# Reordering the tail of the input projection and the start of attention: unit sequence, latent order, and the head-0 prologue on PE, ACT and DVE

A Trainium2 kernel in raw Bass, reviewed for correctness before it was run.

## The reference

~~~python
import math
import jax, jax.numpy as jnp
from jax import lax
import numpy as np
D_MODEL = 1024
BATCH = 1
SEQ = 1024
DEPTH = 2
ATTN_WIDTH = D_MODEL // 2
CONV_CHANNELS = D_MODEL - ATTN_WIDTH
V_HEAD_DIM = 64
N_HEADS = ATTN_WIDTH // V_HEAD_DIM
QK_NOPE_DIM = 64
QK_ROPE_DIM = 32
QK_HEAD_DIM = QK_NOPE_DIM + QK_ROPE_DIM
Q_LORA_RANK = 384
KV_LORA_RANK = 256
CONV_GROUPS = 8
CONV_KERNEL = 3
D_FF = 4 * D_MODEL
PLE_DIM = 256
ROPE_THETA = 10000.0
Q_BLOCK = 128
EPS = 1e-6
IN_SPLITS = (Q_LORA_RANK, KV_LORA_RANK, QK_ROPE_DIM, CONV_CHANNELS, CONV_CHANNELS, CONV_CHANNELS)
IN_WIDTH = sum(IN_SPLITS)
kernel_name = "hybrid_mla_shortconv_sandwich_encoder"
def rms_norm(x, g):
    xf = x.astype(jnp.float32)
    y = xf * lax.rsqrt(jnp.mean(xf * xf, axis=-1, keepdims=True) + EPS)
    return (y * g.astype(jnp.float32)).astype(x.dtype)
def group_rms_norm(x, g, n_groups):
    b, s, w = x.shape
    y = rms_norm(x.reshape(b, s, n_groups, w // n_groups), g.reshape(n_groups, w // n_groups))
    return y.reshape(b, s, w)
def rope_tables(seq):
    inv_freq = 1.0 / (ROPE_THETA ** (jnp.arange(0, QK_ROPE_DIM, 2, dtype=jnp.float32) / QK_ROPE_DIM))
    ang = jnp.arange(seq, dtype=jnp.float32)[:, None] * inv_freq[None, :]
    return jnp.cos(ang), jnp.sin(ang)
def apply_rope(x, cos, sin):
    half = QK_ROPE_DIM // 2
    c = cos.astype(x.dtype)
    s = sin.astype(x.dtype)
    x1, x2 = x[..., :half], x[..., half:]
    return jnp.concatenate([x1 * c - x2 * s, x2 * c + x1 * s], axis=-1)
def latent_attention(q_nope, q_rope, k_nope, k_rope, v):
    b, s, h, _ = q_nope.shape
    nb = s // Q_BLOCK
    qn = q_nope.reshape(b, nb, Q_BLOCK, h, QK_NOPE_DIM).transpose(1, 0, 2, 3, 4)
    qr = q_rope.reshape(b, nb, Q_BLOCK, h, QK_ROPE_DIM).transpose(1, 0, 2, 3, 4)
    scale = 1.0 / math.sqrt(QK_HEAD_DIM)
    def one_block(args):
        qn_b, qr_b = args
        sc = (jnp.einsum('bqhd,bkhd->bhqk', qn_b, k_nope, preferred_element_type=jnp.float32)
              + jnp.einsum('bqhr,bkr->bhqk', qr_b, k_rope, preferred_element_type=jnp.float32))
        w = jax.nn.softmax(sc * scale, axis=-1)
        return jnp.einsum('bhqk,bkhd->bqhd', w.astype(v.dtype), v)
    o = lax.map(one_block, (qn, qr))
    return o.transpose(1, 0, 2, 3, 4).reshape(b, s, h * V_HEAD_DIM)
def short_conv(u, w):
    return lax.conv_general_dilated(
        u, w[:, None, :].astype(u.dtype), window_strides=(1,), padding=((1, 1),),
        dimension_numbers=('NWC', 'WIO', 'NWC'), feature_group_count=u.shape[-1])
def setup_inputs(seed: int = 0) -> dict:
    key = jax.random.key(seed)
    ks = jax.random.split(key, 24)
    f32 = jnp.float32
    def w(k, shape, fan_in):
        return jax.random.normal(k, shape, f32) * (fan_in ** -0.5)
    def gain(k, dim):
        return 1.0 + 0.02 * jax.random.normal(k, (DEPTH, dim), f32)
    return {
        "x": jax.random.normal(ks[0], (BATCH, SEQ, D_MODEL), f32),
        "p": jax.random.normal(ks[1], (DEPTH, BATCH, SEQ, PLE_DIM), f32),
        "g_pre_mix": gain(ks[2], D_MODEL),
        "w_in": w(ks[3], (DEPTH, D_MODEL, IN_WIDTH), D_MODEL),
        "g_q_a": gain(ks[4], Q_LORA_RANK),
        "w_q_b": w(ks[5], (DEPTH, Q_LORA_RANK, N_HEADS * QK_HEAD_DIM), Q_LORA_RANK),
        "g_kv_a": gain(ks[6], KV_LORA_RANK),
        "w_kv_b": w(ks[7], (DEPTH, KV_LORA_RANK, N_HEADS * (QK_NOPE_DIM + V_HEAD_DIM)), KV_LORA_RANK),
        "w_conv": w(ks[8], (DEPTH, CONV_KERNEL, CONV_CHANNELS), CONV_KERNEL),
        "g_attn_out": gain(ks[9], ATTN_WIDTH),
        "g_conv_out": gain(ks[10], CONV_CHANNELS),
        "w_out": w(ks[11], (DEPTH, ATTN_WIDTH + CONV_CHANNELS, D_MODEL), ATTN_WIDTH + CONV_CHANNELS),
        "g_post_mix": gain(ks[12], D_MODEL),
        "g_pre_mlp": gain(ks[13], D_MODEL),
        "w_mlp_up": w(ks[14], (DEPTH, D_MODEL, D_FF), D_MODEL),
        "w_mlp_down": w(ks[15], (DEPTH, D_FF, D_MODEL), D_FF),
        "g_post_mlp": gain(ks[16], D_MODEL),
        "g_pre_ple": gain(ks[17], D_MODEL),
        "w_ple_gate": w(ks[18], (DEPTH, D_MODEL, D_MODEL), D_MODEL),
        "w_ple_proj": w(ks[19], (DEPTH, PLE_DIM, D_MODEL), PLE_DIM),
        "g_post_ple": gain(ks[20], D_MODEL),
    }
def reference(x, p, g_pre_mix, w_in, g_q_a, w_q_b, g_kv_a, w_kv_b, w_conv, g_attn_out,
              g_conv_out, w_out, g_post_mix, g_pre_mlp, w_mlp_up, w_mlp_down, g_post_mlp,
              g_pre_ple, w_ple_gate, w_ple_proj, g_post_ple):
    b, s, _ = x.shape
    cos, sin = rope_tables(s)
    split_at = list(np.cumsum(IN_SPLITS)[:-1])
    for i in range(DEPTH):
        h = rms_norm(x, g_pre_mix[i])
        z = h @ w_in[i]
        z_qa, z_kva, z_kr, gate_b, gate_c, conv_in = jnp.split(z, split_at, axis=-1)
        q = (rms_norm(z_qa, g_q_a[i]) @ w_q_b[i]).reshape(b, s, N_HEADS, QK_HEAD_DIM)
        q_nope = q[..., :QK_NOPE_DIM]
        q_rope = apply_rope(q[..., QK_NOPE_DIM:], cos[:, None, :], sin[:, None, :])
        kv = (rms_norm(z_kva, g_kv_a[i]) @ w_kv_b[i]).reshape(b, s, N_HEADS, QK_NOPE_DIM + V_HEAD_DIM)
        k_nope = kv[..., :QK_NOPE_DIM]
        v = kv[..., QK_NOPE_DIM:]
        k_rope = apply_rope(z_kr, cos, sin)
        attn = latent_attention(q_nope, q_rope, k_nope, k_rope, v)
        conv = gate_b * short_conv(gate_c * conv_in, w_conv[i])
        mix = jnp.concatenate([group_rms_norm(attn, g_attn_out[i], N_HEADS),
                               group_rms_norm(conv, g_conv_out[i], CONV_GROUPS)], axis=-1)
        x = x + rms_norm(mix @ w_out[i], g_post_mix[i])
        hm = rms_norm(x, g_pre_mlp[i])
        f = jnp.square(jax.nn.relu(hm @ w_mlp_up[i])) @ w_mlp_down[i]
        x = x + rms_norm(f, g_post_mlp[i])
        gate = jax.nn.sigmoid(rms_norm(x, g_pre_ple[i]) @ w_ple_gate[i])
        e = p[i] @ w_ple_proj[i]
        x = x + rms_norm(gate * e, g_post_ple[i])
    return x
_drawn_inputs = setup_inputs
def setup_inputs(seed=0):
    import zlib
    import numpy as np
    out = dict(_drawn_inputs(seed))
    spreads = {}
    factors = {'g_q_a': 5.512,
     'g_kv_a': 3.125,
     'g_attn_out': 4.783,
     'g_conv_out': 5.129,
     'g_post_mix': 3.526,
     'g_pre_mlp': 3.687,
     'g_post_mlp': 4.165,
     'g_pre_ple': 8.0,
     'g_post_ple': 4.534}
    for name, (base, spread) in spreads.items():
        noise = np.random.default_rng([zlib.crc32(name.encode()), seed]).standard_normal(out[name].shape)
        drawn = base * np.exp(spread * noise) if base else spread * noise
        out[name] = __import__('jax').numpy.asarray(drawn.astype(out[name].dtype))
    for name, factor in factors.items():
        out[name] = (out[name] * factor).astype(out[name].dtype)
    return out
~~~

## The kernel before

This version passed the check below.

Parts that the change does not touch are left out, as marked.

~~~python
import math
from contextlib import ExitStack
import concourse.bass as bass
import numpy as np
from concourse import mybir
DEPTH, SEQ, D = 2, 1024, 1024
P = 128
HALF = 512
DC = D // P
HEADS, NOPE, ROPE, V_DIM = 8, 64, 32, 64
QK = NOPE + ROPE
Q_RANK, KV_RANK = 384, 256
QC, KVC = Q_RANK // P, KV_RANK // P
CONV = 512
D_FF = 4096
PLE = 256
EPS = 1e-6
UNIT = 1024
SLOTS = 4
RAW = 2
PAIRS = HEADS // 2
IN_UNITS = QC + KVC + 1 + 3 * (CONV // P)
OUT_UNITS = DC
GROUPS = D_FF // (2 * P)
MLP_UNITS = 4 * GROUPS
E_UNITS = 2
GATE_UNITS = DC
UNITS = IN_UNITS + OUT_UNITS + MLP_UNITS + E_UNITS + GATE_UNITS
OUT_ROW, MLP_ROW = IN_UNITS, IN_UNITS + OUT_UNITS
E_ROW, GATE_ROW = UNITS - GATE_UNITS - E_UNITS, UNITS - GATE_UNITS
HEAD_UNIT = 5 * P
STAGES = HEADS
STEPS = SEQ // P
ITEMS = 2 * GROUPS
MIX_STORED = 16 * 2 * (CONV // P + 2 * HEADS)
IN_KIND = ([("q", c) for c in range(QC)] + [("kv", c) for c in range(KVC)]
           + [(k, j) for j in range(3) for k in ("C", "u", "B")] + [("kr", 0), ("C", 3), ("u", 3), ("B", 3)])
IN_SEQ = [0, 1, 2, 3, 4, 5, 6, 7, 0, 1, 2, 3] + list(range(8, IN_UNITS))
OUT_SEQ = list(range(DC)) + [0, 1]
O_AT = len(IN_SEQ)
M_AT = O_AT + len(OUT_SEQ)
U_LEAD, D_LEAD = (M_AT, M_AT + 2), (M_AT + 4, M_AT + 6)
M_LOOP = M_AT + 8
M_END = M_LOOP + 4 * (GROUPS - 2)
U_LAST, D_LAST = (M_END, M_END + 2), (M_END + 4, M_END + 6)
PLE_AT = M_END + 8
PLE_SEQ = [("e", 0), ("p", 0), ("e", 1)] + [("gate", m) for m in range(5)] + [("e", 0), ("p", 1), ("e", 1)]
PLE_SEQ += [("gate", m) for m in (5, 6, 7, 0, 1, 2, 3)]
LOADS = PLE_AT + len(PLE_SEQ)
G_SHIFT = PLE_AT + 11
E_OF = [(PLE_AT, PLE_AT + 2), (PLE_AT + 8, PLE_AT + 10)]
P_OF = [PLE_AT + 1, PLE_AT + 9]
HEAD_SLOT = O_AT % SLOTS
# ... lines 54 to 71 left out
IN_BLOCKS = [range(a, min(a + SLOTS, O_AT)) for a in range(0, O_AT, SLOTS)]
IN_OUTS = [(w, 0) for w in range(8)] + [(w, 1) for w in range(4, 12)]
IN_OUTS += [(w, t) for b in IN_BLOCKS[3:] for t in range(2) for w in b]
OUT_OUTS = [(m, 0) for m in range(4)] + [(2, 1), (3, 1)] + [(m, t) for t in range(2) for m in range(4, 8)] + [(0, 1), (1, 1)]
OUT_UNIT = [O_AT + m for m, t in OUT_OUTS[:14]] + [O_AT + 8, O_AT + 9]
GATE_OUTS = [(m, 0) for m in range(DC)] + [(m, 1) for m in (4, 5, 6, 7, 0, 1, 2, 3)]
GATE_UNIT = [PLE_AT + 3 + n for n in range(5)] + [G_SHIFT + n for n in range(3)]
GATE_UNIT += [PLE_AT + 7] + [G_SHIFT + n for n in range(3)] + [G_SHIFT + 3 + n for n in range(4)]
PLE_OUTS = [("e", m) for m in range(8)] + [("gate", n) for n in range(5)] + [("e", 8 + m) for m in range(8)]
PLE_OUTS += [("gate", n) for n in range(5, 16)]
MERGED = [(0, 1, 2), (3, 4, 5), (6, 7)]
BY_ACT = ("C", "B")
BY_DVE = ("q", "kv", "kr")
def outputs_of(kinds, n):
    return sum(kind_of(w)[0] in kinds for w, _ in IN_OUTS[:n])
CHUNKS = CONV // P
MULT_AT = [15, 22, 29, 35]
CSTAT_AT = [17, 24, 31]
CY_AT = [18, 25, 32]
CLO_AT = [19, 26, 33]
HEAD_AT = 31
LSQ_AT = [13, 13, 18, 19]
LSTAT_AT = [15, 17, 21, 23]
LF_AT = [16, 18, 22, 24]
LY_AT = [17, 19, 23, 25]
LATENTS = [(c, t) for t in range(2) for c in (3, 4)] + [(c, t) for t in range(2) for c in (0, 1, 2)]
LORA = [range(QC), range(QC, QC + KVC)]
SPLIT_AT = {n: SLOTS + n for n in range(4)}
SPLIT_AT.update({n: n for n in range(8, 16)})
SPLIT_AT.update({20: 16, 21: 17, 22: 18, 23: 19, 28: 20, 29: 21})
IN_BANK = [n if n < 6 else (n - 2) % 4 for n in range(len(IN_OUTS))]
IN_CHUNKS = {0: (0,), 1: (1, 2), 2: (3, 4), 3: (5, 6), 4: (7,)}
def chunks(k, t, *cs):
    return [("chunk", k, t, c) for c in cs]
def splits(*ws):
    return [("split", w) for w in ws]
def hidden(q, *outs):
    return [("hidden", q, i) for i in outs]
# ... lines 110 to 113 left out
OUT_ORDER = [("out", 0)] + splits(O_AT + 4) + [("out", 1)] + splits(O_AT + 5) + [("out", 2), ("out", 3)]
# ... lines 115 to 118 left out
LEAD_ORDER = [("pre", 0, 0)] + hidden(0, 0) + splits(D_LEAD[0]) + hidden(0, 1) + splits(D_LEAD[0] + 1) + [("post", 0, 1)]
# ... lines 120 to 125 left out
LAST_ORDER = finish(0, *range(8)) + splits(U_LAST[1], U_LAST[1] + 1) + hidden(ITEMS - 2, 0) + [("post", 1, 0)] + chunks(1, 0, 0)
# ... lines 127 to 130 left out
PLE_ORDER = [("embed", 0, m) for m in range(4)] + [("post", 1, 1), ("embed", 0, 4)] + chunks(1, 1, 0) + splits(PLE_AT + 4)
# ... lines 132 to 175 left out
SQUARES = [(0, "pre", -1, 0, c) for c in range(DC)]
# ... lines 177 to 182 left out
SUMMED = {}
# ... lines 184 to 189 left out
ADDED = [e for e in SQUARES if not is_first(e)]
# ... lines 191 to 193 left out
G_Q, G_KV, G_ATT, G_CONV = 0, 3, 5, 9
G_POST = [13, 29, 45]
G_PRE = [21, 37, 53]
G_TAP = 61
G_FIRST = 73
G_ALL = 81
def encoder(nc, x_in, w_units, w_head, p_in, gains, table, consts, out):
    f32, f32r = mybir.dt.float32, mybir.dt.float32r
    ALU, ACT, AX = mybir.AluOpType, mybir.ActivationFunctionType, mybir.AxisListType
    SCALE = 1.0 / math.sqrt(QK)
    ctx = ExitStack()
    def sb(name, shape, dt, where=ctx):
        return where.enter_context(nc.sbuf_tensor(name, shape, dt))
    def sem(name):
        return ctx.enter_context(nc.semaphore(name))
    def dram(name, shape, dt):
        return nc.dram_tensor(name, shape, dt, kind="Internal").ap()
    def hs(t):
        return slice(t * HALF, (t + 1) * HALF)
    with ctx:
# ... lines 214 to 233 left out
        HA, HB = 5, 7
# ... lines 235 to 262 left out
        ps = ctx.enter_context(nc.psum_tensor("ps", [P, 8, HALF], f32))
# ... lines 264 to 369 left out
        NORMS = 3
# ... lines 371 to 374 left out
        UPS, DOWNS, ADDS = 2 * ITEMS, DC * (ITEMS - 2), DC * (ITEMS - 3)
# ... lines 376 to 409 left out
        gatt = gv[:, G_ATT:G_ATT + PAIRS]
        def head_unit(a, low):
            ring, held = ((wh, hh), (wl, hl))[low]
            return held[:, HB, 0:HEAD_UNIT].rearrange("p (k m) -> p k m", k=5) if a else ring[:, HEAD_SLOT, 0:5, :]
# ... lines 414 to 434 left out
        def _(sp):
# ... lines 436 to 465 left out
            for L in range(DEPTH):
# ... lines 467 to 517 left out
                def load_mix(c, done):
                    sp.dma_start(hh[:, c, :].bitcast(f32), mix_hi[c]).then_inc(done, 16)
                    sp.dma_start(hl[:, c, :].bitcast(f32), mix_lo[c]).then_inc(done, 16)
                sp.wait_ge(q_out, (L + 1) * 2 * HEADS)
                sp.wait_ge(mix_stored, L * MIX_STORED + MIX_STORED - 96)
# ... lines 523 to 558 left out
        def _(pe):
# ... lines 560 to 599 left out
            for L in range(DEPTH):
                R = pre_at(L, -1)
                def conv_stat(j, t):
                    pe.wait_ge(cv_sq, L * 8 + 2 * j + t + 1)
                    if j:
# ... lines 605 to 616 left out
                for n in range(0 if L else SLOTS, len(IN_OUTS) + 1):
                    if n < len(IN_OUTS):
# ... lines 619 to 632 left out
                        ready = pre_ready(R, t) if n in (0, 8) else None
                        unit_output(IN_BANK[n], slot_of(w), t, ready).then_inc(in_out, 1)
                        if n == 0:
                            post_stats(L - 1, 2, 1)
# ... lines 637 to 641 left out
                    for j in range(CHUNKS - 1):
                        if CSTAT_AT[j] == n:
                            conv_stat(j, 0)
                            conv_stat(j, 1)
                def keys_and_values(h, a, t, bank):
                    if t == 0:
                        pe.wait_ge(stage_lo, L * STAGES + h + 2)
# ... lines 649 to 651 left out
                    last.then_inc(kv_out, 1)
                def queries(h, a, t, bank):
                    for k in range(QC):
                        last = split_product(ps[:, bank, :], head_unit(a, 0)[:, k, :], head_unit(a, 1)[:, k, :],
                                             hh[:, k, hs(t)], hl[:, k, hs(t)], k == 0, k == QC - 1)
                    last.then_inc(q_out, 1)
                def values_by_token(h, a, t, bank):
                    pe.wait_ge(v_f, (L * HEADS + h) * 2 + 2)
                    for c in range(STEPS):
# ... lines 661 to 664 left out
                PIECES = {0: (keys_and_values, 0, 6), 1: (keys_and_values, 1, 6), 3: (values_by_token, 0, 5),
                          4: (queries, 0, 7), 5: (queries, 1, 7)}
                def scores(h, a, s):
                    if s % 4 == 0:
                        pe.wait_ge(q_lo, (L * HEADS + h) * 2 + s // 4 + 1)
# ... lines 670 to 683 left out
                def transposes(h, s, first, piece):
                    S = step(L, h, s)
# ... lines 686 to 697 left out
                def bank_free(h, s, first):
                    H = L * HEADS + h
# ... lines 700 to 724 left out
                def head(h, a, first=False, last=False):
                    for s in range(STEPS):
# ... lines 727 to 739 left out
                        if s >= 2:
                            H = L * HEADS + h
                            if s == 2 and last:
                                pe.wait_ge(o_ln, H * 2 - 1)
                            if s == 2 and not last:
                                pe.wait_ge(k_lo, H * 2 + 4)
                            if s == 6 and last:
                                pe.wait_ge(o_ln, H * 2)
                            if s == 6 and not last:
                                pe.wait_ge(q_f, H * 2 + 4)
                            values(h, a, (s - 2) // 2, s % 2)
                        elif not first:
                            values(h - 1, 1 - a, 3, s)
                pe.wait_ge(lr_lo, L * 10 + 2)
                keys_and_values(0, 0, 0, 0)
                pe.wait_ge(lr_lo, L * 10 + 4)
                keys_and_values(0, 0, 1, 1)
                pe.wait_ge(lr_lo, L * 10 + 7)
                queries(0, 0, 0, 2)
                conv_stat(CHUNKS - 1, 0)
                conv_stat(CHUNKS - 1, 1)
                values_by_token(0, 0, 0, 3)
                pe.wait_ge(lr_lo, L * 10 + 10)
                queries(0, 0, 1, 6)
                pe.wait_ge(v_ones, L * 2 + 2)
                scores(0, 0, 0)
                scores(0, 0, 1)
                head(0, 0, first=True)
                head(1, 1)
                with pe.Fori(1, PAIRS - 1) as j:
                    head(2 * j, 0)
                    head(2 * j + 1, 1)
                head(HEADS - 2, 0)
                head(HEADS - 1, 1, last=True)
                values(HEADS - 1, 1, 3, 0)
                values(HEADS - 1, 1, 3, 1)
                def mix_part(n, order, start, stop):
                    m, t = OUT_OUTS[n]
                    slot = slot_of(OUT_UNIT[n])
                    for i, k in enumerate(order):
                        last = split_product(ps[:, n % 4, :], wh[:, slot, k, :], wl[:, slot, k, :],
                                             hh[:, k, hs(t)], hl[:, k, hs(t)], start and i == 0, stop and i == len(order) - 1)
                    return last
                for n in range(4):
# ... lines 784 to 883 left out
                def ple_bank(v):
                    if v < 4:
                        pe.wait_ge(up_v, L * UPS + 2 * (ITEMS - 2) + v + 1)
                    else:
                        kind, n = PLE_OUTS[v - 4]
                        pe.wait_ge(e_copy if kind == "e" else gate_z, L * 16 + n + 1)
                    return v % 4
                def embed(t, ms):
# ... lines 892 to 921 left out
        def _(act):
            def table_of_exp_and_ln():
                nc.scalar.add_instruction(mybir.InstLoadActFuncSet(
                    name=nc.get_next_instruction_name(), act_func_set_id=6, ins=[], outs=[],
                    engine=mybir.EngineType.Activation))
            def copy(dst, src, **more):
                return nc.scalar.activation(dst, src, ACT.Copy, **more)
            def split_unit(L, w):
# ... lines 930 to 932 left out
                if L or w >= SLOTS:
                    act.wait_ge(*slot_free(L, w))
                copy(wh[:, slot_of(w), :, :].rearrange("p k m -> p (k m)"), raw[:, w % RAW, :]).then_inc(w_hi, 1)
            def split_loop(L, i, g):
                act.wait_ge(w_in[i % RAW], 32 * g + ((L * (LOADS // RAW) + (M_LOOP - 8 + i) // RAW) * 16 + 16))
                act.wait_ge(*loop_use(L, i, g - 1))
                copy(wh[:, (i + 1) % SLOTS, :, :].rearrange("p k m -> p (k m)"), raw[:, i % RAW, :]).then_inc(w_hi, 1)
            def split_stage(L, k, dst):
                act.wait_ge(stage_in, (L * STAGES + k) * 16 + 16)
                copy(dst, stage[:, 0:dst.shape[1]]).then_inc(stage_hi, 1)
            taken = []
            def square(e, src):
# ... lines 945 to 966 left out
            def pre_chunk(L, k, t, c):
# ... lines 968 to 970 left out
                else:
                    act.wait_ge(x_new, post_at(L, k) * 16 + t * 8 + c + 1)
                    if k == 2 and L + 1 == DEPTH:
                        return
                copy(hh[:, c, hs(t)], x[:, t, c, :], scale=gv[:, g_at + c:g_at + c + 1]).then_inc(pre_hi, 1)
                e = (0, "pre", -1, t, c) if L is None else (L + 1, "pre", -1, t, c) if k == 2 else (L, "pre", k, t, c)
                square(e, x[:, t, c, :])
# ... lines 978 to 986 left out
            for L in range(DEPTH):
# ... lines 988 to 990 left out
                for n in range(len(IN_OUTS)):
# ... lines 992 to 999 left out
                    if kind == "C":
                        act.wait_ge(in_out, L * 36 + n + 1)
                        if j:
                            act.wait_ge(u_raw, L * 8 + 2 * (j - 1) + t + 1)
                        copy(cc[:, hs(t)], ps[:, IN_BANK[n], :]).then_inc(in_act, 1)
                    if kind == "B":
                        act.wait_ge(in_out, L * 36 + n + 1)
                        if j >= 2:
                            act.wait_ge(cv_raw, L * 4 + j - 1)
                        copy(bb[:, j % 2, hs(t)], ps[:, IN_BANK[n], :]).then_inc(in_act, 1)
                    if n == 8:
                        factor(rpre[:, 1, :], 7, D, pre_stat, pre_ln, pre_r, pre_at(L, -1) * 2 + 2)
                    if kind == "kr":
                        act.wait_ge(kr_f, L * 2 + t + 1)
                        for a in range(2):
                            copy(kh[NOPE:P, a, hs(t)], kr[NOPE:P, :]).then_inc(kr_hi, 1)
                    for i in range(4):
                        if LF_AT[i] == n:
                            rank = KV_RANK if i % 2 else Q_RANK
                            factor(accy[:, i % 2, :], 6, rank, lr_stat, lr_ln, lr_r, L * 4 + i + 1)
                    for i in range(4):
                        if LSQ_AT[i] == n:
                            if i == 0:
                                act.wait_ge(in_dve, L * 12 + outputs_of(BY_DVE, 13))
                            if i >= 2:
                                act.wait_ge(lr_y, L * 10 + (3, 5)[i - 2])
                                act.wait_ge(in_dve, L * 12 + outputs_of(BY_DVE, 16))
                            for c in LORA[i % 2]:
                                square((L, "lora", i, i // 2, c), zr[:, c, hs(i // 2)])
                    for j in range(CHUNKS - 1):
                        if MULT_AT[j] + 1 == n:
                            for t2 in range(2):
                                act.wait_ge(cv_done, L * 8 + 2 * j + t2 + 1)
                                nc.scalar.activation(cvs[:, t2, :], cv[:, hs(t2)], ACT.Square).then_inc(cv_sq, 1)
                        if CSTAT_AT[j] + 1 == n:
                            for t2 in range(2):
                                factor(cvr[:, t2, :], 4 + t2, 64, cv_stat, cv_ln, cv_r, L * 8 + 2 * j + t2 + 1)
                        if CY_AT[j] + 1 == n:
                            if j:
                                act.wait_ge(mix_stored, L * MIX_STORED + 32 * j)
                            for t2 in range(2):
                                act.wait_ge(cv_y, L * 8 + 2 * j + t2 + 1)
                                copy(cyh[:, hs(t2)], cv[:, hs(t2)]).then_inc(cv_hi, 1)
                    if n == 0 and L:
                        post_factor(L - 1, 2, 1)
                    for c in IN_CHUNKS.get(n, ()):
                        pre_chunk(*((L - 1, 2) if L else (None, -1)), 1, c)
                    if n in SPLIT_AT:
                        split_unit(L, SPLIT_AT[n])
                    if n == HEAD_AT:
                        act.wait_ge(*last_use(L, O_AT - SLOTS))
                        split_head(L, 0, 0)
                def latents(a, b):
                    for c, t in LATENTS[a:b]:
                        copy(hh[:, c, hs(t)], zr[:, c, hs(t)]).then_inc(lr_hi, 1)
                def keys_and_values(h, a, t, bank):
                    H = L * HEADS + h
                    act.wait_ge(kv_out, H * 2 + t + 1)
                    copy(accy[:, t, :], ps[:, bank, :]).then_inc(v_f, 1)
                    copy(kh[0:NOPE, a, hs(t)], ps[0:NOPE, bank, :]).then_inc(k_hi, 1)
                def queries(h, a, t, bank):
                    act.wait_ge(q_f, (L * HEADS + h) * 2 + t + 1)
                    copy(hh[:, HA + a, hs(t)], (tmp, xacc)[t][:, :]).then_inc(q_hi, 1)
                def values_by_token(h, a, t, bank):
                    act.wait_ge(v_out, L * HEADS + h + 1)
                    copy(vh[:, :, 2 * a * V_DIM:(2 * a + 1) * V_DIM],
                         ps[:, bank, :].rearrange("p (c d) -> p c d", c=STEPS)).then_inc(v_hi, 1)
                PIECES = {0: (keys_and_values, 0, 6), 1: (keys_and_values, 1, 6), 3: (values_by_token, 0, 5),
                          4: (queries, 0, 7), 5: (queries, 1, 7)}
                def exponentials(h, s):
                    act.wait_ge(s_neg, step(L, h, s) + 1)
                    nc.scalar.activation(pr[:, s % 2, :], ps[:, 2 * (s % 2):2 * (s % 2) + 2, :].rearrange("p b n -> p (b n)"),
                                         ACT.Exp, bias=nm[:, s % 2:s % 2 + 1], scale=SCALE).then_inc(s_exp, 1)
                def high_of_transposed(h, s, first):
                    G = s // 2
# ... lines 1075 to 1082 left out
                def outputs(h, a, t):
                    O = (L * HEADS + h) * 2 + t
                    act.wait_ge(pv_out, 2 * O + 2)
                    act.wait_ge(o_lo, O + 1)
                    nc.scalar.activation(sq[:, 0, :], ps[:, 6 + t, :], ACT.Square).then_inc(o_sq, 1)
                    copy(of[rows(a), :], ps[rows(a), 6 + t, :]).then_inc(o_copy, 1)
                def output_factor(h, a, t):
                    factor(sq[rows(a), 1, :], 6 + t, V_DIM, o_var, o_ln, o_r, (L * HEADS + h) * 2 + t + 1, None, rows(a))
                def high_of_output(h, a, t):
                    O = (L * HEADS + h) * 2 + t
                    act.wait_ge(o_y, O + 1)
                    act.wait_ge(mix_stored, L * MIX_STORED + 128 + (h * 2 + t) * 32)
                    copy(yh[rows(a), :], of[rows(a), :]).then_inc(o_hi, 1)
                def head(h, a, first=False, last=False):
                    for s in range(STEPS):
# ... lines 1098 to 1117 left out
                                split_head(L, h + 2, a)
                            elif a == 1 and not last:
                                split_head(L, h + 2, a)
                            if last:
                                split_unit(L, O_AT + 1)
                        if s == 7:
                            output_factor(h, a, 0)
                            if last:
                                split_unit(L, O_AT + 2)
                                split_unit(L, O_AT + 3)
                        if last and s == 5:
                            split_unit(L, O_AT)
                act.wait_ge(in_out, L * 36 + 36)
                act.wait_ge(lr_y, L * 10 + 10)
                latents(0, 10)
                keys_and_values(0, 0, 0, 0)
                keys_and_values(0, 0, 1, 1)
                for t in range(2):
                    act.wait_ge(cv_done, L * 8 + 6 + t + 1)
                    nc.scalar.activation(cvs[:, t, :], cv[:, hs(t)], ACT.Square).then_inc(cv_sq, 1)
                queries(0, 0, 0, 2)
                for t in range(2):
                    factor(cvr[:, t, :], 4 + t, 64, cv_stat, cv_ln, cv_r, L * 8 + 6 + t + 1)
                act.wait_ge(mix_stored, L * MIX_STORED + 96)
                for t in range(2):
                    act.wait_ge(cv_y, L * 8 + 6 + t + 1)
                    copy(cyh[:, hs(t)], cv[:, hs(t)]).then_inc(cv_hi, 1)
                values_by_token(0, 0, 0, 3)
                queries(0, 0, 1, 6)
                split_head(L, 1, 1)
                exponentials(0, 0)
                head(0, 0, first=True)
                head(1, 1)
                with act.Fori(1, PAIRS - 1) as j:
                    head(2 * j, 0)
                    head(2 * j + 1, 1)
                head(HEADS - 2, 0)
                head(HEADS - 1, 1, last=True)
                high_of_output(HEADS - 1, 1, 0)
                outputs(HEADS - 1, 1, 1)
                output_factor(HEADS - 1, 1, 1)
                high_of_output(HEADS - 1, 1, 1)
                def items(order):
# ... lines 1161 to 1186 left out
                def mixed(n):
                    m, t = OUT_OUTS[n]
                    act.wait_ge(mix_out, L * 16 + n + 1)
                    if n == 0:
                        act.wait_ge(mix_stored, (L + 1) * MIX_STORED)
                    copy(facc[:, t, m, :], ps[:, n % 4, :]).then_inc(mix_copy, 1)
                    act.wait_ge(mix_copy, L * 16 + n + 1)
                    square((L, "post", 0, t, m), facc[:, t, m, :])
# ... lines 1195 to 1199 left out
                def down_first(m):
                    act.wait_ge(down_out, L * DOWNS + m + 1)
                    copy(facc[:, 0, m, :], ps[:, 4 + m % 3, :]).then_inc(down_copy, 1)
                def down_square(t, m):
                    act.wait_ge(down_add, L * ADDS + ADDS - (3, 1)[t] * DC + m + 1)
                    square((L, "post", 1, t, m), facc[:, t, m, :])
                def embedding(t, c):
                    n = t * 8 + c
                    act.wait_ge(e_out, L * 16 + n + 1)
                    copy(facc[:, t, c, :], ps[:, PLE_OUTS.index(("e", n)) % 4, :]).then_inc(e_copy, 1)
                def sigmoid(n):
                    act.wait_ge(gate_z, L * 16 + n + 1)
# ... lines 1212 to 1232 left out
        def _(dve):
            V = nc.vector
            def low(dst, whole, high):
                return V.tensor_tensor(dst, whole, high.bitcast(f32), ALU.subtract)
            def split_unit(L, w):
# ... lines 1238 to 1246 left out
            def split_stage(L, k, dst, high):
                dve.wait_ge(stage_hi, L * STAGES + k + 1)
                low(dst, stage[:, 0:dst.shape[1]], high).then_inc(stage_lo, 1)
            def split_head(L, h, a):
                split_stage(L, h, head_unit(a, 1).rearrange("p k m -> p (k m)"), head_unit(a, 0).rearrange("p k m -> p (k m)"))
# ... lines 1252 to 1261 left out
            def pre_low(L, k, t, c):
                g_at = G_FIRST if L is None else G_PRE[k]
                R = 0 if L is None else pre_at(L, k)
                dve.wait_ge(pre_hi, R * 16 + t * 8 + c + 1)
                V.scalar_tensor_tensor(hl[:, c, hs(t)], x[:, t, c, :], gv[:, g_at + c:g_at + c + 1],
                                       hh[:, c, hs(t)].bitcast(f32), ALU.mult, ALU.subtract).then_inc(pre_lo, 1)
            def residual_chunk(L, k, t, c):
                i = post_at(L, k) * 16 + t * 8 + c + 1
# ... lines 1270 to 1292 left out
            for L in range(DEPTH):
                def conv_taps(j):
                    dve.wait_ge(u_done, L * 8 + 2 * j + 2)
                    if j:
# ... lines 1297 to 1302 left out
                def conv_gate(j):
                    dve.wait_ge(tap, L * 12 + 3 * j + 3)
                    dve.wait_ge(in_act, L * 16 + outputs_of(BY_ACT, IN_OUTS.index((IN_SEQ.index(IN_KIND.index(("B", j))), 1)) + 1))
                    V.tensor_tensor(cv[:, :], cv[:, :], bb[:, j % 2, :], ALU.mult).then_inc(cv_raw, 1)
                def conv_norm(j):
                    for t in range(2):
                        dve.wait_ge(cv_r, L * 8 + 2 * j + t + 1)
                        V.scalar_tensor_tensor(cv[:, hs(t)], cv[:, hs(t)], gv[:, G_CONV + j:G_CONV + j + 1],
                                               cvr[:, t, :], ALU.mult, ALU.mult).then_inc(cv_y, 1)
                def conv_low(j):
                    for t in range(2):
                        dve.wait_ge(cv_hi, L * 8 + 2 * j + t + 1)
                        low(cyl[:, hs(t)], cv[:, hs(t)], cyh[:, hs(t)]).then_inc(cv_lo, 1)
                for n in range(len(IN_OUTS)):
                    w, t = IN_OUTS[n]
                    kind, j = kind_of(w)
                    if n in (0, 8):
                        dve.wait_ge(pre_r, pre_at(L, -1) * 2 + t + 1)
                    if n == 4 and L:
                        dve.wait_ge(x_stored[0], L * 32)
                    if n == 6:
                        dve.wait_ge(pads, L * 2 + 2)
                    if n == 15:
                        dve.wait_ge(gains_in, L * 16 + 16)
                    if n == 18:
                        if L:
                            dve.wait_ge(x_stored[1], L * 32)
                        dve.wait_ge(squared, square_at(last_of(L, "pre", -1, 1)))
                    if n == 26:
                        dve.wait_ge(tab_in, L * 16 + 16)
                    if kind not in BY_ACT:
                        dve.wait_ge(in_out, L * 36 + n + 1)
                    src = ps[:, IN_BANK[n], :]
                    if kind in ("q", "kv"):
                        V.tensor_tensor(zr[:, j + (QC if kind == "kv" else 0), hs(t)], src, rpre[:, t, :], ALU.mult).then_inc(in_dve, 1)
                    if kind == "u":
                        dve.wait_ge(in_act, L * 16 + outputs_of(BY_ACT, n))
                        V.tensor_tensor(uu[:, 1 + t * HALF:1 + (t + 1) * HALF], src, cc[:, hs(t)], ALU.mult).then_inc(u_raw, 1)
                    if kind == "kr":
                        one, both = slice(NOPE, QK), slice(NOPE, P)
                        if t == 1:
                            dve.wait_ge(kr_lo, L * 4 + 2)
                            dve.wait_ge(kr_hi, L * 4 + 2)
                        V.tensor_tensor(sq[one, 0, :], ps[QK:P, IN_BANK[n], :], tab[QK:P, hs(t)], ALU.mult)
                        V.tensor_tensor(kr[one, :], ps[one, IN_BANK[n], :], tab[one, hs(t)], ALU.mult).then_inc(kr_cos, 1)
                        dve.wait_ge(kr_cos, L * 2 + t + 1)
                        V.tensor_tensor(kr[QK:P, :], kr[one, :], sq[one, 0, :], ALU.add).then_inc(kr_sum, 1)
                        dve.wait_ge(kr_sum, L * 2 + t + 1)
                        V.tensor_tensor(kr[one, :], kr[one, :], sq[one, 0, :], ALU.add).then_inc(in_dve, 1)
                        dve.wait_ge(in_dve, L * 12 + outputs_of(BY_DVE, n + 1))
                        V.tensor_tensor(kr[both, :], kr[both, :], rpre[both, t, :], ALU.mult).then_inc(kr_f, 1)
                        for a in range(2):
                            dve.wait_ge(kr_hi, L * 4 + 2 * t + a + 1)
                            low(kl[both, a, hs(t)], kr[both, :], kh[both, a, hs(t)]).then_inc(kr_lo, 1)
                    for i in range(4):
                        if LY_AT[i] == n:
                            dve.wait_ge(lr_r, L * 4 + i + 1)
                            for c in LORA[i % 2]:
                                z = zr[:, c, hs(i // 2)]
                                V.scalar_tensor_tensor(z, z, gv[:, G_Q + c:G_Q + c + 1], accy[:, i % 2, :],
                                                       ALU.mult, ALU.mult).then_inc(lr_y, 1)
                    for j in range(CHUNKS - 1):
                        if CLO_AT[j] + 1 == n:
# ... lines 1366 to 1375 left out
                        if L:
                            residual_chunk(L - 1, 2, 1, c)
                        else:
                            pre_low(None, -1, 1, c)
                        if L == 0 or c:
                            add_square((L, "pre", -1, 1, c - 1 if L else c))
                        if L and c == DC - 1:
                            add_square((L, "pre", -1, 1, c))
                    if n in SPLIT_AT:
                        split_unit(L, SPLIT_AT[n])
                    if n == HEAD_AT:
                        split_head(L, 0, 0)
                def latents(a, b):
                    for i in range(a, b):
                        c, t = LATENTS[i]
                        dve.wait_ge(lr_hi, L * 10 + i + 1)
                        low(hl[:, c, hs(t)], zr[:, c, hs(t)], hh[:, c, hs(t)]).then_inc(lr_lo, 1)
                def keys_and_values(h, a, t, bank):
                    dve.wait_ge(k_hi, (L * HEADS + h) * 2 + t + 1)
                    low(kl[0:NOPE, a, hs(t)], ps[0:NOPE, bank, :], kh[0:NOPE, a, hs(t)]).then_inc(k_lo, 1)
                def queries(h, a, t, bank):
                    dve.wait_ge(q_out, (L * HEADS + h) * 2 + t + 1)
                    V.tensor_tensor((tmp, xacc)[t][:, :], ps[:, bank, :], tab[:, hs(t)], ALU.mult).then_inc(q_f, 1)
                def low_of_queries(h, a, t):
                    dve.wait_ge(q_hi, (L * HEADS + h) * 2 + t + 1)
                    low(hl[:, HA + a, hs(t)], (tmp, xacc)[t][:, :], hh[:, HA + a, hs(t)]).then_inc(q_lo, 1)
                def values_by_token(h, a, t, bank):
                    at = (slice(None), slice(None), slice(2 * a * V_DIM, (2 * a + 1) * V_DIM))
                    dve.wait_ge(v_hi, L * HEADS + h + 1)
                    low(vl[at], ps[:, bank, :].rearrange("p (c d) -> p c d", c=STEPS), vh[at]).then_inc(v_lo, 1)
                PIECES = {0: (keys_and_values, 0, 6), 1: (keys_and_values, 1, 6), 3: (values_by_token, 0, 5),
                          4: (queries, 0, 7), 5: (queries, 1, 7)}
                def maxima(h, s):
                    S = step(L, h, s)
# ... lines 1410 to 1414 left out
                def low_of_transposed(h, s):
                    G = s // 2
# ... lines 1417 to 1425 left out
                def low_of_output(h, a, t):
                    dve.wait_ge(o_hi, (L * HEADS + h) * 2 + t + 1)
                    low(yl[rows(a), :], of[rows(a), :], yh[rows(a), :]).then_inc(o_lo, 1)
                def head(j, a, first=False, last=False):
                    h = 2 * j + a
# ... lines 1431 to 1448 left out
                                output(h - 1, 1 - a, 1, before)
                            if s == 5:
                                low_of_output(h - 1, 1 - a, 1)
                        if s == 6 and not last and not (isinstance(h, int) and h == HEADS - 2):
                            split_head(L, h + 2, a)
                        if last and s == 5:
                            split_unit(L, O_AT)
                        if last and s == 6:
                            split_unit(L, O_AT + 1)
                        if last and s == 7:
                            split_unit(L, O_AT + 2)
                            split_unit(L, O_AT + 3)
                conv_taps(CHUNKS - 1)
                latents(0, 7)
                conv_gate(CHUNKS - 1)
                latents(7, 10)
                keys_and_values(0, 0, 0, 0)
                keys_and_values(0, 0, 1, 1)
                queries(0, 0, 0, 2)
                low_of_queries(0, 0, 0)
                conv_norm(CHUNKS - 1)
                conv_low(CHUNKS - 1)
                values_by_token(0, 0, 0, 3)
                queries(0, 0, 1, 6)
                low_of_queries(0, 0, 1)
                maxima(0, 0)
                maxima(0, 1)
                split_head(L, 1, 1)
                head(0, 0, first=True)
                head(0, 1)
                with dve.Fori(1, PAIRS - 1) as j:
                    head(j, 0)
                    head(j, 1)
                head(PAIRS - 1, 0)
                head(PAIRS - 1, 1, last=True)
                output(HEADS - 1, 1, 0, PAIRS - 1)
                low_of_output(HEADS - 1, 1, 0)
                output(HEADS - 1, 1, 1, PAIRS - 1)
                low_of_output(HEADS - 1, 1, 1)
# ... lines 1488 to 1510 left out
                def hidden_one(q, b, i, t):
# ... lines 1512 to 1514 left out
                    dve.wait_ge(up_sq, k)
                    low(gl[:, i, hs(b)], stage[:, hs(0)], gh[:, i, hs(b)]).then_inc(up_lo, 1)
                def add_one(q, t, m, banks):
                    if banks == 3:
# ... lines 1519 to 1557 left out
        def _(pool):
# ... lines 1559 to 1569 left out
            for L in range(DEPTH):
                for n in range(len(IN_OUTS)):
# ... lines 1572 to 1586 left out
                    for j in range(CHUNKS):
                        if MULT_AT[j] == n:
                            pool.wait_ge(cv_raw, L * 4 + j + 1)
                            for t2 in range(2):
                                nc.gpsimd.tensor_tensor(cv[:, hs(t2)], cv[:, hs(t2)], rpre[:, t2, :], ALU.mult).then_inc(cv_done, 1)
                    for e in squares_of_in(L, n):
                        if e[1] == "lora":
                            add_square(e)
                pool.wait_ge(lr_lo, L * 10 + 10)
                nc.gpsimd.tensor_tensor(carry[:, :], eps[:, :], eps[:, :], ALU.add)
                nc.gpsimd.memset(vh[:, :, V_DIM:2 * V_DIM].bitcast(f32), 1.0).then_inc(v_ones, 1)
# ... lines 1598 to 1601 left out
def kernel(**inputs):
# ... lines 1603 to 1671 left out
    args = [nc.dram_tensor(k, v.shape, mybir.dt.from_np(v.dtype), kind="ExternalInput").ap() for k, v in arrays.items()]
    args.append(nc.dram_tensor("out", [P, DC, SEQ], mybir.dt.float32, kind="ExternalOutput").ap())
# ... lines 1674 to 1678 left out
~~~

## The change

The change shortens the stretch between the input projection and the first attention head. The rope-key unit moves behind the last conv C and u units, so the final block is `kr` and `B3`, and chunk 3's taps can start at output 33. Latents are ordered by token half, so the first half is split into high and low while PE still produces the second half. Keys, queries and the first scores of head 0 then start earlier, and the statistics and norm of conv chunk 3 fill the gaps behind them.

~~~diff
--- before.py
+++ after.py
@@ -34,9 +34,9 @@
 ITEMS = 2 * GROUPS
 MIX_STORED = 16 * 2 * (CONV // P + 2 * HEADS)
 IN_KIND = ([("q", c) for c in range(QC)] + [("kv", c) for c in range(KVC)]
            + [(k, j) for j in range(3) for k in ("C", "u", "B")] + [("kr", 0), ("C", 3), ("u", 3), ("B", 3)])
-IN_SEQ = [0, 1, 2, 3, 4, 5, 6, 7, 0, 1, 2, 3] + list(range(8, IN_UNITS))
+IN_SEQ = [0, 1, 2, 3, 4, 5, 6, 7, 0, 1, 2, 3, 8, 9, 10, 11, 12, 13, 15, 16, 14, 17]
 OUT_SEQ = list(range(DC)) + [0, 1]
 O_AT = len(IN_SEQ)
 M_AT = O_AT + len(OUT_SEQ)
 U_LEAD, D_LEAD = (M_AT, M_AT + 2), (M_AT + 4, M_AT + 6)
@@ -93,9 +93,9 @@
 LSQ_AT = [13, 13, 18, 19]
 LSTAT_AT = [15, 17, 21, 23]
 LF_AT = [16, 18, 22, 24]
 LY_AT = [17, 19, 23, 25]
-LATENTS = [(c, t) for t in range(2) for c in (3, 4)] + [(c, t) for t in range(2) for c in (0, 1, 2)]
+LATENTS = [(c, t) for t in range(2) for c in (3, 4, 0, 1, 2)]
 LORA = [range(QC), range(QC, QC + KVC)]
 SPLIT_AT = {n: SLOTS + n for n in range(4)}
 SPLIT_AT.update({n: n for n in range(8, 16)})
 SPLIT_AT.update({20: 16, 21: 17, 22: 18, 23: 19, 28: 20, 29: 21})
@@ -751,20 +751,20 @@
                         elif not first:
                             values(h - 1, 1 - a, 3, s)
                 pe.wait_ge(lr_lo, L * 10 + 2)
                 keys_and_values(0, 0, 0, 0)
-                pe.wait_ge(lr_lo, L * 10 + 4)
+                pe.wait_ge(lr_lo, L * 10 + 5)
+                queries(0, 0, 0, 2)
+                pe.wait_ge(lr_lo, L * 10 + 7)
                 keys_and_values(0, 0, 1, 1)
-                pe.wait_ge(lr_lo, L * 10 + 7)
-                queries(0, 0, 0, 2)
-                conv_stat(CHUNKS - 1, 0)
-                conv_stat(CHUNKS - 1, 1)
-                values_by_token(0, 0, 0, 3)
                 pe.wait_ge(lr_lo, L * 10 + 10)
                 queries(0, 0, 1, 6)
+                values_by_token(0, 0, 0, 3)
+                scores(0, 0, 0)
+                conv_stat(CHUNKS - 1, 0)
+                scores(0, 0, 1)
+                conv_stat(CHUNKS - 1, 1)
                 pe.wait_ge(v_ones, L * 2 + 2)
-                scores(0, 0, 0)
-                scores(0, 0, 1)
                 head(0, 0, first=True)
                 head(1, 1)
                 with pe.Fori(1, PAIRS - 1) as j:
                     head(2 * j, 0)
@@ -1048,11 +1048,13 @@
                         split_unit(L, SPLIT_AT[n])
                     if n == HEAD_AT:
                         act.wait_ge(*last_use(L, O_AT - SLOTS))
                         split_head(L, 0, 0)
-                def latents(a, b):
-                    for c, t in LATENTS[a:b]:
-                        copy(hh[:, c, hs(t)], zr[:, c, hs(t)]).then_inc(lr_hi, 1)
+                    if n >= 33 and n % 2:
+                        act.wait_ge(in_out, L * 36 + n + 1)
+                        act.wait_ge(lr_y, L * 10 + 10)
+                        for c, t2 in LATENTS[5 * t:5 * t + 5]:
+                            copy(hh[:, c, hs(t2)], zr[:, c, hs(t2)]).then_inc(lr_hi, 1)
                 def keys_and_values(h, a, t, bank):
                     H = L * HEADS + h
                     act.wait_ge(kv_out, H * 2 + t + 1)
                     copy(accy[:, t, :], ps[:, bank, :]).then_inc(v_f, 1)
@@ -1126,27 +1128,24 @@
                                 split_unit(L, O_AT + 2)
                                 split_unit(L, O_AT + 3)
                         if last and s == 5:
                             split_unit(L, O_AT)
-                act.wait_ge(in_out, L * 36 + 36)
-                act.wait_ge(lr_y, L * 10 + 10)
-                latents(0, 10)
                 keys_and_values(0, 0, 0, 0)
+                queries(0, 0, 0, 2)
                 keys_and_values(0, 0, 1, 1)
+                queries(0, 0, 1, 6)
+                values_by_token(0, 0, 0, 3)
                 for t in range(2):
                     act.wait_ge(cv_done, L * 8 + 6 + t + 1)
                     nc.scalar.activation(cvs[:, t, :], cv[:, hs(t)], ACT.Square).then_inc(cv_sq, 1)
-                queries(0, 0, 0, 2)
+                exponentials(0, 0)
                 for t in range(2):
                     factor(cvr[:, t, :], 4 + t, 64, cv_stat, cv_ln, cv_r, L * 8 + 6 + t + 1)
                 act.wait_ge(mix_stored, L * MIX_STORED + 96)
                 for t in range(2):
                     act.wait_ge(cv_y, L * 8 + 6 + t + 1)
                     copy(cyh[:, hs(t)], cv[:, hs(t)]).then_inc(cv_hi, 1)
-                values_by_token(0, 0, 0, 3)
-                queries(0, 0, 1, 6)
                 split_head(L, 1, 1)
-                exponentials(0, 0)
                 head(0, 0, first=True)
                 head(1, 1)
                 with act.Fori(1, PAIRS - 1) as j:
                     head(2 * j, 0)
@@ -1312,8 +1311,13 @@
                 def conv_low(j):
                     for t in range(2):
                         dve.wait_ge(cv_hi, L * 8 + 2 * j + t + 1)
                         low(cyl[:, hs(t)], cv[:, hs(t)], cyh[:, hs(t)]).then_inc(cv_lo, 1)
+                def latents(a, b):
+                    for i in range(a, b):
+                        c, t = LATENTS[i]
+                        dve.wait_ge(lr_hi, L * 10 + i + 1)
+                        low(hl[:, c, hs(t)], zr[:, c, hs(t)], hh[:, c, hs(t)]).then_inc(lr_lo, 1)
                 for n in range(len(IN_OUTS)):
                     w, t = IN_OUTS[n]
                     kind, j = kind_of(w)
                     if n in (0, 8):
@@ -1327,9 +1331,9 @@
                     if n == 18:
                         if L:
                             dve.wait_ge(x_stored[1], L * 32)
                         dve.wait_ge(squared, square_at(last_of(L, "pre", -1, 1)))
-                    if n == 26:
+                    if kind == "kr" and t == 0:
                         dve.wait_ge(tab_in, L * 16 + 16)
                     if kind not in BY_ACT:
                         dve.wait_ge(in_out, L * 36 + n + 1)
                     src = ps[:, IN_BANK[n], :]
@@ -1384,13 +1388,11 @@
                     if n in SPLIT_AT:
                         split_unit(L, SPLIT_AT[n])
                     if n == HEAD_AT:
                         split_head(L, 0, 0)
-                def latents(a, b):
-                    for i in range(a, b):
-                        c, t = LATENTS[i]
-                        dve.wait_ge(lr_hi, L * 10 + i + 1)
-                        low(hl[:, c, hs(t)], zr[:, c, hs(t)], hh[:, c, hs(t)]).then_inc(lr_lo, 1)
+                    if n == 33:
+                        latents(0, 5)
+                        conv_taps(CHUNKS - 1)
                 def keys_and_values(h, a, t, bank):
                     dve.wait_ge(k_hi, (L * HEADS + h) * 2 + t + 1)
                     low(kl[0:NOPE, a, hs(t)], ps[0:NOPE, bank, :], kh[0:NOPE, a, hs(t)]).then_inc(k_lo, 1)
                 def queries(h, a, t, bank):
@@ -1457,23 +1459,21 @@
                             split_unit(L, O_AT + 1)
                         if last and s == 7:
                             split_unit(L, O_AT + 2)
                             split_unit(L, O_AT + 3)
-                conv_taps(CHUNKS - 1)
-                latents(0, 7)
+                latents(5, 10)
                 conv_gate(CHUNKS - 1)
-                latents(7, 10)
                 keys_and_values(0, 0, 0, 0)
-                keys_and_values(0, 0, 1, 1)
                 queries(0, 0, 0, 2)
                 low_of_queries(0, 0, 0)
+                keys_and_values(0, 0, 1, 1)
+                queries(0, 0, 1, 6)
+                low_of_queries(0, 0, 1)
+                values_by_token(0, 0, 0, 3)
+                maxima(0, 0)
+                maxima(0, 1)
                 conv_norm(CHUNKS - 1)
                 conv_low(CHUNKS - 1)
-                values_by_token(0, 0, 0, 3)
-                queries(0, 0, 1, 6)
-                low_of_queries(0, 0, 1)
-                maxima(0, 0)
-                maxima(0, 1)
                 split_head(L, 1, 1)
                 head(0, 0, first=True)
                 head(0, 1)
                 with dve.Fori(1, PAIRS - 1) as j:
~~~

## The check

The check is the build for the chip, then a run in the instruction-level simulator with its race detector on. The run must end, and the outputs must be finite and agree with the reference within bounds. The ways it can end:

A. it passes
B. a data race: two accesses to the same memory (SBUF, PSUM or DRAM) that nothing orders, a PSUM bank conflict among them
C. a semaphore race: a wait that different increments can meet, or an increment or clear that is not ordered with a wait and can change what the wait sees
D. deadlock or hang: instructions wait on each other for ever, whether the build finds the cycle, the simulator stops, or the run times out
E. NaN or inf turns up in an output or on the way
F. wrong values: finite, but they differ from the reference by more than the check allows
G. a read of memory that was never written or still holds another tile's data, or an access out of bounds
H. the build refuses the kernel: no space, an operand or instruction that the hardware rules do not allow, or a check of the builder such as low-precision accumulation
I. the chip stops the program with an error

## The review, before the run

**Output order, recomputed.** From output 16 on, `IN_OUTS` runs blocks of up to four units, all of t=0 and then all of t=1. The new `IN_SEQ` makes block 16–19 equal to u2, B2, C3, u3.

- New: 24 u2/0, 25 B2/0, 26 C3/0, 27 u3/0, 28 u2/1, 29 B2/1, 30 C3/1, 31 u3/1, 32 kr/0, 33 B3/0, 34 kr/1, 35 B3/1.
- Old: u2 at 24 and 28, C3 at 27 and 31, u3 at 32 and 34.

Chunk 3's u/0 now comes before chunk 2's u/1. This is the place that deserves the least trust, because both buffers on this path are single.

**`cc` (ACT writes C, DVE reads it for u).** ACT guards reuse with `act.wait_ge(u_raw, L * 8 + 2 * (j - 1) + t + 1)`.
- For C3/1 the threshold is L*8+6.
- `u_raw` now rises in the order u0/0, u0/1, u1/0, u1/1, u2/0, u3/0, u2/1, u3/1. The sixth increment is u3/0, and the real last reader of `cc[:, hs(1)]`, u2/1, is the seventh.
- ACT's write at n=30 is therefore not ordered after DVE's read at n=28.
- No other visible path closes it. ACT's n=29 wait is `cv_raw` at L*4+1. Bank 0 for output 30 was last used by output 26, which ACT itself drains. The `cv_done` wait of chunk 2 comes after the C copy within n=30.

**`uu` (DVE writes, a later step finishes it, the taps read it).** The write is `uu[:, 1 + t * HALF:1 + (t + 1) * HALF]`, with no chunk index.
- DVE writes u2/0 at 24, then u3/0 over the same columns at 27. `conv_taps(2)` needs both halves of chunk 2, so it cannot come before 28.
- Previously `conv_taps(2)`, with its wait on `u_done`, stood between the two writers. Now DVE shows no `u_done` wait before overwriting.
- `u_done` is not incremented in the visible DVE or ACT code, so it presumably comes from Pool's scaling of `uu`, which is left out. If so, Pool's work on u2/0 and DVE's u3/0 write are also unordered.
- `conv_taps(2)` waits for `u_done` L*8+6. If Pool follows `IN_OUTS`, the sixth increment would be u3/0's and not u2/1's.
- Even with lucky timing, u3/0 has overwritten chunk 2's first half before the taps can read it.

The Trainium skill's "The Big Picture" page says engines run in parallel and that unsynchronised access to the same memory is a real hazard. A race detector should object here before outputs are compared.

**Semaphore kind.** `u_raw` is shown incremented by DVE alone, in program order. The threshold is reached deterministically but names the wrong event. This is a data race, not an ambiguous wait.

**Deadlock.** If Pool waits with 2*j+t+1, u3/0 waits for 7, which DVE supplies at n=28 without needing Pool. No cycle found in the visible code. In the new prologue, `scores(0, 0, 0)` needs neither the chunk 3 statistics nor `exponentials`, and ACT squares chunk 3 before its first exponential.

**Latents.** The counts agree: PE needs 2, 5, 7 and 10 in the order kv/0, q/0, kv/1, q/1. ACT overwrites half 0 of `hh` after `in_out` 34, when outputs 32 and 33, the last t=0 readers, are finished. Half 1 waits for 36. Safe.

**kr.** The `tab_in` wait follows the kind, `in_dve` counts come from `outputs_of`, and `kr_hi` and `kr_lo` keep t order. Safe.

**bb.** B3 still waits `cv_raw` L*4+2, which is chunk 1's gate and frees slot 1. Safe.

**PSUM.** Banks 2 and 3 are reused by `scores(0, 0, 1)` soon after `queries` and `values_by_token`. Those guards are in code left out, so a small doubt remains.

**Shapes and numerics.** Sequence length stays 22, slots and unit widths are unchanged, and no new dtype or uninitialised buffer appears.

Chances: A 5%, B 79%, C 3%, D 4%, E 1%, F 6%, G 1%, H 1%, I 0%.

Forecast: B.

## The result

The version failed with a data race.

~~~text
RaceCondition: Single-core race (core 0)
WRITE(uu) without proper synchronization with prior op WRITE(uu) which is Pool instruction #27, but this WRITE is only synchronized with Pool instructions through #25.
Prior Instruction I-17769 :  PL TensorTensor wait:S[u_once]>=5 out=[dt.float32@uu_set+1:[[1026, 128], [1, 512]]] in=[dt.float32@uu_set+1:[[1026, 128], [1, 512]], dt.float32@rpre_set:[[1024, 128], [1, 512]]] op=AluOpType.mult  update:S[u_done]++1
Current Instruction I-14176 : DVE TensorTensor wait:S[in_act]>=12 out=[dt.float32@uu_set+1:[[1026, 128], [1, 512]]] in=[dt.float32@ps_set+512:[[4096, 128], [1, 512]], dt.float32@cc_set:[[1024, 128], [1, 512]]] op=AluOpType.mult  update:S[u_raw]++1
~~~

## The repair

A later version passed the same check. Against the failing version:

~~~diff
--- before.py
+++ after.py
@@ -29,19 +29,19 @@
 OUT_ROW, MLP_ROW = IN_UNITS, IN_UNITS + OUT_UNITS
 E_ROW, GATE_ROW = UNITS - GATE_UNITS - E_UNITS, UNITS - GATE_UNITS
 HEAD_UNIT = 5 * P
 STAGES = HEADS
 STEPS = SEQ // P
 ITEMS = 2 * GROUPS
 MIX_STORED = 16 * 2 * (CONV // P + 2 * HEADS)
 IN_KIND = ([("q", c) for c in range(QC)] + [("kv", c) for c in range(KVC)]
            + [(k, j) for j in range(3) for k in ("C", "u", "B")] + [("kr", 0), ("C", 3), ("u", 3), ("B", 3)])
-IN_SEQ = [0, 1, 2, 3, 4, 5, 6, 7, 0, 1, 2, 3, 8, 9, 10, 11, 12, 13, 15, 16, 14, 17]
+IN_SEQ = [0, 1, 2, 3, 4, 5, 6, 7, 0, 1, 2, 3] + list(range(8, IN_UNITS))
 OUT_SEQ = list(range(DC)) + [0, 1]
 O_AT = len(IN_SEQ)
 M_AT = O_AT + len(OUT_SEQ)
 U_LEAD, D_LEAD = (M_AT, M_AT + 2), (M_AT + 4, M_AT + 6)
 M_LOOP = M_AT + 8
 M_END = M_LOOP + 4 * (GROUPS - 2)
 U_LAST, D_LAST = (M_END, M_END + 2), (M_END + 4, M_END + 6)
 PLE_AT = M_END + 8
 PLE_SEQ = [("e", 0), ("p", 0), ("e", 1)] + [("gate", m) for m in range(5)] + [("e", 0), ("p", 1), ("e", 1)]
@@ -744,22 +744,24 @@
                             if s == 2 and not last:
                                 pe.wait_ge(k_lo, H * 2 + 4)
                             if s == 6 and last:
                                 pe.wait_ge(o_ln, H * 2)
                             if s == 6 and not last:
                                 pe.wait_ge(q_f, H * 2 + 4)
                             values(h, a, (s - 2) // 2, s % 2)
                         elif not first:
                             values(h - 1, 1 - a, 3, s)
+                pe.wait_ge(u_raw, L * 8 + 8)
                 pe.wait_ge(lr_lo, L * 10 + 2)
                 keys_and_values(0, 0, 0, 0)
                 pe.wait_ge(lr_lo, L * 10 + 5)
                 queries(0, 0, 0, 2)
+                pe.wait_ge(in_act, L * 16 + 16)
                 pe.wait_ge(lr_lo, L * 10 + 7)
                 keys_and_values(0, 0, 1, 1)
                 pe.wait_ge(lr_lo, L * 10 + 10)
                 queries(0, 0, 1, 6)
                 values_by_token(0, 0, 0, 3)
                 scores(0, 0, 0)
                 conv_stat(CHUNKS - 1, 0)
                 scores(0, 0, 1)
                 conv_stat(CHUNKS - 1, 1)
@@ -1385,19 +1387,18 @@
                             add_square((L, "pre", -1, 1, c - 1 if L else c))
                         if L and c == DC - 1:
                             add_square((L, "pre", -1, 1, c))
                     if n in SPLIT_AT:
                         split_unit(L, SPLIT_AT[n])
                     if n == HEAD_AT:
                         split_head(L, 0, 0)
                     if n == 33:
                         latents(0, 5)
-                        conv_taps(CHUNKS - 1)
                 def keys_and_values(h, a, t, bank):
                     dve.wait_ge(k_hi, (L * HEADS + h) * 2 + t + 1)
                     low(kl[0:NOPE, a, hs(t)], ps[0:NOPE, bank, :], kh[0:NOPE, a, hs(t)]).then_inc(k_lo, 1)
                 def queries(h, a, t, bank):
                     dve.wait_ge(q_out, (L * HEADS + h) * 2 + t + 1)
                     V.tensor_tensor((tmp, xacc)[t][:, :], ps[:, bank, :], tab[:, hs(t)], ALU.mult).then_inc(q_f, 1)
                 def low_of_queries(h, a, t):
                     dve.wait_ge(q_hi, (L * HEADS + h) * 2 + t + 1)
                     low(hl[:, HA + a, hs(t)], (tmp, xacc)[t][:, :], hh[:, HA + a, hs(t)]).then_inc(q_lo, 1)
@@ -1454,18 +1455,19 @@
                         if s == 6 and not last and not (isinstance(h, int) and h == HEADS - 2):
                             split_head(L, h + 2, a)
                         if last and s == 5:
                             split_unit(L, O_AT)
                         if last and s == 6:
                             split_unit(L, O_AT + 1)
                         if last and s == 7:
                             split_unit(L, O_AT + 2)
                             split_unit(L, O_AT + 3)
+                conv_taps(CHUNKS - 1)
                 latents(5, 10)
                 conv_gate(CHUNKS - 1)
                 keys_and_values(0, 0, 0, 0)
                 queries(0, 0, 0, 2)
                 low_of_queries(0, 0, 0)
                 keys_and_values(0, 0, 1, 1)
                 queries(0, 0, 1, 6)
                 low_of_queries(0, 0, 1)
                 values_by_token(0, 0, 0, 3)
~~~

## Which parts matter

Each of these was run through the same check:

- the repair without its part at lines 757 to 757 (from `pe.wait_ge(lr_lo, L * 10 + 7)`) of the failing version: passed the check
- only the part of the repair at lines 38 to 38 (from `IN_SEQ = [0, 1, 2, 3, 4, 5, 6, 7, 0, 1, 2, 3, 8, 9, 10, 11, 12, 13, 15`) of the failing version: deadlocked ("DeadlockException: Deadlock detected! / simulate(): machine quiescent with 63 timeline(s) still parked — deadlock: /   core 0 I-10772: parked on SemWait { wait: SyncWait { sync_type: semaphore, id: 170, ant_name: Some("q_f"), wait_mode: sem_ge_imm, wait_value: Some(1), wait_reg: None }, receive_overhead_ns: 8 }")
- the repair without its part at lines 753 to 753 (from `pe.wait_ge(lr_lo, L * 10 + 2)`) of the failing version: failed with a data race ("PsumBankConflict: PSUM bank conflict (core 0): PE WRITE(ps) and the earlier DVE READ(ps) both use PSUM bank 0, partitions 0-31, and nothing orders them: the earlier instruction is DVE instruction #126 and engine PE is only synchronized with DVE instructions through #122. Two engines may not access one 2048-byte PSUM bank within the same 32-partition quadrant at the same time, reads included and whether or not their bytes overlap (here partitions 0-127 on DVE and 0-127 on PE): the bank is one single-ported RAM per partition and the hardware does not arbit")
- the repair without its part at lines 1394 to 1394 (from `conv_taps(CHUNKS - 1)`) of the failing version: deadlocked ("DeadlockException: Deadlock detected! / simulate(): machine quiescent with 26 timeline(s) still parked — deadlock: /   core 0 I-10773: parked on SemWait { wait: SyncWait { sync_type: semaphore, id: 162, ant_name: Some("kv_out"), wait_mode: sem_ge_imm, wait_value: Some(1), wait_reg: None }, receive_overhead_ns: 8 }")
- the repair without its part at lines 1463 to 1463 (from `latents(5, 10)`) of the failing version: deadlocked ("DeadlockException: Deadlock detected! / simulate(): machine quiescent with 56 timeline(s) still parked — deadlock: /   core 0 I-10776: parked on SemWait { wait: SyncWait { sync_type: semaphore, id: 170, ant_name: Some("q_f"), wait_mode: sem_ge_imm, wait_value: Some(1), wait_reg: None }, receive_overhead_ns: 8 }")
- only the part of the repair at lines 753 to 753 (from `pe.wait_ge(lr_lo, L * 10 + 2)`) of the failing version: failed with a data race, as before

## Why

**Which instructions collided.** The changed `IN_SEQ` puts units 15 and 16 (C3, u3) in the same block as units 12 and 13 (u2, B2). From output 16 on, `IN_OUTS` runs each block for t=0 and then for t=1. That gives 24 u2/0, 25 B2/0, 26 C3/0, 27 u3/0, 28 u2/1, and on to 31 u3/1.

The tool's DVE instruction is output 27, u3/0, in layer 0:
- its wait is `in_act` 12, and `outputs_of(BY_ACT, 27)` counts 12;
- it reads `ps_set+512`, which is bank 1, and `IN_BANK[27]` is 1;
- it writes `uu_set+1`, the t=0 half.

The Pool instruction waits for `u_once` 5 and multiplies the same half by `rpre`. The u outputs run 6, 10, 17, 21, 24, so the fifth is u2/0. Its Pool code is left out, but the printed operands fit the final scaling of u2/0, which raises `u_done`.

**Why nothing orders them.** `uu` holds one chunk. Its columns depend on t only: `uu[:, 1 + t * HALF:1 + (t + 1) * HALF]`. DVE's visible guard against Pool's scaling of `uu` is the `u_done` wait in `conv_taps`. `conv_taps(2)` needs both halves of chunk 2, so it cannot be correct before output 28, yet u3/0 overwrites half 0 at 27. DVE is therefore behind on Pool (through #25, when #27 matters).

**What removes it.** Restoring `IN_SEQ` removes the race. u3/0 moves back to output 32, after both u2 outputs and with room for `conv_taps(2)` between. This is a cure: the overwrite no longer precedes the use, and no wait is added for `uu`.

Restoring it alone deadlocks. On DVE, `conv_taps(CHUNKS - 1)` at n == 33 stands before u3/1, now at n = 34. It waits for `u_done` 8, which Pool can raise only after u3/1. ACT's `q_f` wait is left parked. So the taps must move behind u3/1, and the repair puts them behind the loop:
- keeping the call at 33 deadlocks, with PE held at `u_raw` 8 and ACT parked on `kv_out`;
- dropping the later call deadlocks too, since `conv_gate` waits for taps that never come.

**A second fault.** `pe.wait_ge(u_raw, L * 8 + 8)` is needed for another reason. `latents(0, 5)` at n == 33 lets PE pass `lr_lo` 2 and write bank 0. That signal comes before DVE's read of output 34, whose bank is (34−2)%4 = 0. Without the wait, the restored order gives a bank 0 conflict. In the failing version output 34 is kr/1, also read by DVE, so the same hole exists by count (not run in isolation). There `u_raw` 8 is reached at output 31 and would not close it.

**What is not needed.** `pe.wait_ge(in_act, L * 16 + 16)` is redundant: the repair passes without it. ACT copies B3/1 before the second half's latents, so `lr_lo` 7 already implies it.

**Not settled.** `conv_taps(2)`'s exact position and Pool's code are left out. The `cc` hazard, where C3/1 waits for `u_raw` 6 but the real reader u2/1 is the seventh increment, was never reported, because the run stopped earlier. The repair without the `IN_SEQ` part was not run.

## On a chip

Yes: by the code, u3/0 overwrites the half of `uu` that chunk 2's taps still need, even with lucky timing, and the Trainium skill's "The Big Picture" calls unsynchronised access to one memory a real hazard. The second fault, on PSUM bank 0, could do harm as well if PE writes before DVE has read output 34, or if the two accesses meet: the Trainium skill's "PSUM — Partial Sum Buffer" says such an overlap is not arbitrated but raises an error and spoils the data. Neither was run on a chip.

## The review in hindsight

The forecast was right and the cause was named. The deciding step was rebuilding `IN_OUTS` from the new `IN_SEQ` and seeing that "DVE writes u2/0 at 24, then u3/0 over the same columns at 27". The review then noted that DVE shows no `u_done` wait in between and inferred the Pool work on u2/0 that the tool reported.

There is a real flaw. Under PSUM the review looked only at "Banks 2 and 3", and it closed "Latents" after checking counts and the reuse of `hh`. It did not ask what the earlier `lr_lo` meant for the bank that `keys_and_values(0, 0, 0, 0)` writes. Before the change the latents came after DVE's whole loop, so `lr_lo` also proved that every output had been read. With `latents(0, 5)` at n == 33 that proof is gone for output 34. `IN_BANK`, which is printed, gives bank 0 for it. The run without the `u_raw` wait shows this conflict on the restored order.

## What to carry to other kernels

When a schedule list is reordered, rebuild the output order with numbers. For every buffer without a chunk index, check that the last user of one chunk still precedes the first writer of the next, and that thresholds such as 2*j+t+1 still count the event they name. When a signal is moved earlier, list everything its old place also proved, PSUM bank reads included, and add a wait for each that no remaining wait still proves. When an order is restored, move calls that wait on it as well: here restoring the list alone deadlocked.
